# A change to a kernel

A Trainium2 kernel in raw Bass. Each change is traced through the code before it is run; then its result is given, and at the end why.

## The inputs

From the reference program:

~~~python
D_MODEL = 1024
BATCH = 1
SEQ = 512
DEPTH = 2
GRID_W = 64
CTX_LEN = 256
CHUNK = 128
A_HEADS = 4
A_HEAD_DIM = 128
A_W = A_HEADS * A_HEAD_DIM
B_GROUPS = 4
B_GROUP_DIM = 128
B_W = B_GROUPS * B_GROUP_DIM
AB_IN = 3 * A_W + 2 * B_W
AB_OUT = A_W + B_W
C_HEADS = 16
C_KV_HEADS = 4
C_GROUP = C_HEADS // C_KV_HEADS
C_HEAD_DIM = 64
C_Q_W = C_HEADS * C_HEAD_DIM
C_KV_W = C_KV_HEADS * C_HEAD_DIM
C_IN = 2 * C_Q_W + 2 * C_KV_W
WINDOW = 128
Q_BLOCK = 128
ROPE_BASE = 10000.0
NORM_EPS = 1e-6
NEG_INF = -1e30
N_EVEN = (DEPTH + 1) // 2
N_ODD = DEPTH // 2
DEPTH_2 = 1
N_META = 16
SSD_HEAD_DIM = 64
SSD_INNER = D_MODEL
SSD_HEADS = SSD_INNER // SSD_HEAD_DIM
SSD_GROUPS = 2
SSD_STATE = 128
SSD_CONV = 4
SB_HEAD_DIM = 64
SB_WIDTH = D_MODEL
SB_HEADS = SB_WIDTH // SB_HEAD_DIM
MIX_WIDTH = SSD_INNER + SB_WIDTH
D_FF = 256 * ((8 * D_MODEL // 3 + 255) // 256)
FFN_CONV = 3
EPS = 1e-6
XBC_WIDTH = SSD_INNER + 2 * SSD_GROUPS * SSD_STATE
OFF_Z = 0
OFF_XBC = OFF_Z + SSD_INNER
def setup_inputs(seed=0):
    out = dict(first_inputs(seed))
    for name, value in second_inputs(seed + 1).items():
        if name != "x":
            out[name + "_2"] = value
    return out
def setup_inputs(seed=0):
    import zlib
    import numpy as np
    out = dict(_drawn_inputs(seed))
    spreads = {}
    factors = {'ctx': 2.9,
     'norm_g': 5.743,
     'v_norm_g': 8.0,
     'spatial_b': 8.0,
     'sink_logit': 8.0,
     'ssd_conv_b_2': 6.845,
     'ffn_conv_b_2': 8.0}
    for name, (base, spread) in spreads.items():
        noise = np.random.default_rng([zlib.crc32(name.encode()), seed]).standard_normal(out[name].shape)
        drawn = base * np.exp(spread * noise) if base else spread * noise
        out[name] = __import__('jax').numpy.asarray(drawn.astype(out[name].dtype))
    for name, factor in factors.items():
        out[name] = (out[name] * factor).astype(out[name].dtype)
    return out
~~~

## The kernel

This version passes the check below. Parts that the changes do not touch are left out, as marked.

~~~python
from contextlib import ExitStack
import numpy as np
import concourse.bass as bass
from concourse import mybir
ALU = mybir.AluOpType
ACT = mybir.ActivationFunctionType
AX = mybir.AxisListType
F32 = mybir.dt.float32
F32R = mybir.dt.float32r
P = 128
D = 1024
KC = D // P
# ... lines 13 to 18 left out
TP = PAD + T2
NT = TP // P
# ... lines 21 to 81 left out
    before = np.where(r[None, :] < r[:, None], 0.0, NEG)
# ... lines 83 to 103 left out
def two_blocks(nc, x, c, ctx, c_ctx, norm_g, ada_w, ada_b, w_in_ab, v_norm_g, spatial_w, spatial_b,
# ... lines 105 to 109 left out
    with stack:
# ... lines 111 to 130 left out
        before = sb("before", [P, P])
# ... lines 132 to 208 left out
        v_sb, sb_relu, sb_neg, sb_sum, sb_wT = plan(
            ("v_sb", [P, 2, NT, P]), ("sb_relu", [P, SB_BUFS, T2]), ("sb_neg", [P, SB_BUFS, T2]),
            ("sb_sum", [P, SB_BUFS, T2]), ("sb_wT", [P, SB_BUFS, NT, P]), start=mixer)
# ... lines 212 to 223 left out
            return ps[:, 512 * b:512 * (b + n)]
        gemm_ps = [bank(0, 2), bank(2, 2)]
        pair_ps = [bank(4, 2), bank(6, 2)]
        def sem(name):
            return stack.enter_context(nc.semaphore(name))
        names = """vec_in x_in consts_in small_in dft_in vec_turned cols_ready cond_ready x_turned x_ready
            vec2_in ada_rows rows_taken rows_turned ada1_in ada_acc ada_sums mod_ready mod1_ready gate1_ready fill_ready raw0 raw1 split_half split slab_done evac0 evac1 slab_taken
            sq sq_used ssq std rstd rstd_rows hp op_hi op_ready norm_done
            v_turned v_stat v_std v_ready sw_turned sw_ready spatial ya_ready ch_dft pq_ready seq_dft yb_ready
            rope_ready vtok_turned vtok_ready att_in scores nmax sink_ready sink_col exps recips p_turned p_copied p_last att_out att_rows att_gate
            conv_in conv_done dt_e dt_l dt_ready chunk_in chunk_turned chunk_sums chunk_scaled chunk_b chunk_acs dec_in dec_ready
            chunk_e seg_ready seg_e ssd_operands ssd_y ssd_state ssd_used
            z_evac seg_sub z_silu gated rows_kept sb_evac sb_vt sb_v sb_scores sb_in sb_l sb_d sb_wr sb_wt sb_wc sb_o sb_y
            normed gate_conv gelu ffn_f ffn_hi out_turned out_ready out_ready_act stored
            pe_gate act_gate act_steps dve_steps pool_steps""".split()
        s = {n: sem("s_" + n) for n in names}
        s_ada_first = [sem(f"s_ada_first{j}") for j in range(ADA_FIRST)]
        s_ada_in = [sem(f"s_ada_in{j}") for j in range(ADA_RING)]
        s_raw = [s["raw0"], s["raw1"]]
        s_evac = [s["evac0"], s["evac1"]]
        SMALL = 16 * 5
        def col(name, k, n=1):
            i = COL[name] + k
            return cols[:, i // P, i % P:i % P + n]
        def ada_rows_at(j):
            return bank(7 if j % 2 == 0 else 3)[0:2, :]
        def block_done(name, n):
            return SLAB0[name] + n * PER[name]
        def all_evacuated(eng, name):
            last = BLOCK0[name] + SLABS[name] // PER[name]
            eng.wait_ge(s_evac[0], 1 + (last + 1) // 2)
            eng.wait_ge(s_evac[1], 1 + last // 2)
        def seg2(ap):
            return ap.rearrange("p (h n) -> p h n", h=2)[:, :, 0:HALF]
        def two(ap):
            return ap.rearrange("p (h n) -> p h n", h=2)
        SEG_X = [(0, S)]
        SEG_XC = [(0, S), (S, CTX)]
        SEG_2 = [(0, HALF), (HALF, HALF)]
        TILES_XC = [(t * P, P) for t in range(SX // P)]
        TILES_X = TILES_XC[:S // P]
        TILES_2 = [(0, META)] + [(META + t * P, P) for t in range(S // P)]
        def lat(k):
            return xT[:, k, META:T2]
        NORMS = {
            "l0": (0, TILES_XC, 0, sq0, hp0), "l1": (1, TILES_XC, 0, sq1, hp1),
            "final": (2, TILES_X, 0, sq1, hp1), "pre": (3, TILES_2, PAD, sq2, hp2),
            "ssd": (4, TILES_2, PAD, sq2, hp2), "sbn": (5, TILES_2, PAD, sq2, hp2),
            "post": (6, TILES_2, PAD, sq2, hp2), "ffn": (7, TILES_2, PAD, sq3, hp3),
            "fin": (8, TILES_2, PAD, sq4, hp4)}
        HP0 = {"l0": 0, "l1": 8, "pre": 16, "ssd": 24, "sbn": 32, "ffn": 40}
        def norm_sources(name, k):
            if name in ("l0", "l1"):
                layer = int(name[1])
                return [(lat(k), 0, S, modg[:, layer, 0, k:k + 1], mod[:, 24 * layer + k, 0:1]),
                        (ctxT[:, k, :], S, CTX, modg[:, layer, 1, k:k + 1], mod[:, 24 * layer + k, 1:2])]
            if name == "final":
                return [(lat(k), 0, S, col("final_g", k), None)]
            src, gain = {"pre": (xT[:, k, :], "mix_pre"), "ssd": (zs[:, k, PAD:TP], "ssd_norm"),
                         "sbn": (ysb[:, k, :], "sb_norm"), "post": (mixT[:, k, :], "mix_post"),
                         "ffn": (xT[:, k, :], "ffn_pre"), "fin": (fT[:, k, :], "ffn_post")}[name]
            return [(src, 0, T2, col(gain, k), None)]
        OPERAND = {"l0": (op_hi, op_lo, 0), "l1": (op_hi, op_lo, 0), "pre": (xn_hi, xn_lo, 0),
                   "ssd": (ys_hi, ys_lo, 0), "sbn": (xn_hi, xn_lo, 0), "ffn": (u_hi, u_lo, 0)}
        def rstd_rows(name, c0, n):
            base = NORMS[name][2]
            return pair_ps[0][:, base + c0:base + c0 + n]
        def y0_chunk(k):
            return zT[:, k if k < 4 else 8 + k, :]
        def att_lat(n):
            lo, hi = max(n - 1, 0), min(n + 1, S // P - 1)
            return lo, hi - lo + 1
        STEPS = [(g, c2, n) for g in range(4) for c2 in range(2) for n in range(S // P)]
        NS = len(STEPS)
        PER_PAIR = S // P
        def att_scores(par, w):
            return pair_ps[par][:, CTX - 1:S + w]
        def att_out(st):
            return bank(2 + st % 2)[:, 0:P]
        def att_rows(st):
# ... lines 304 to 310 stand in the diff
        def sb_unit(u):
            m, v = divmod(u, len(SBU))
            par, blk = SBU[v]
            if blk == 0:
                return m, par, blk, 2 * 32, 0, META, u % SB_BUFS
            return m, par, blk, P, META + (blk - 1) * P, META + blk * P, u % SB_BUFS
        def sb_out(u):
            m, v = divmod(u, len(SBU))
            return NT * m + (v + 1) // 2
        def sb_outputs(u):
            return u % len(SBU) % 2 == 0
        SB_CHUNKS = {0: 4, 2: 3, 3: 3, 4: 2, 5: 3, 6: 3, 7: 2, 8: 4, 9: 4,
# ... lines 323 to 329 stand in the diff
            _n = 1 if sb_unit(_u)[5] <= 512 else 2
            _turn += _u % SBN in SB_GAPS
            assert _turn % 6 + _n <= 6
            SB_BANKS.append((2 + _turn % 6, _n))
            _held = [(_turn + _j) % 6 for _j in range(_n)]
            SB_HELD[_u % SBN] = sorted({_holder[_j] - _u // SBN * SBN for _j in _held if _j in _holder})
            _holder.update({_j: _u for _j in _held})
            _turn += _n
        assert _turn % 6 == 0
        def sb_bank(u):
            return bank(*SB_BANKS[u % SBN])
        def sb_key0(u):
            return S - META if SB_BANKS[u % SBN][1] == 2 else 0
        def sb_tile(u, t):
            return t * P if t == 0 or SB_BANKS[u % SBN][1] == 1 else S + (t - 1) * P
        def sb_live(i, u):
            return u < SBN and not (u < 0 and isinstance(i, int) and i == 0)
        def sb_wait(eng, what, per, i, n):
            if not isinstance(i, int) or per * i + n > 0:
                eng.wait_ge(s[what], n + per * i)
        def sb_scored(u, last):
            return u < SBN or u == SBN and not last
        def sb_steps(last):
            return SBN + (SB_SKEW if last else 0)
        block = stack.enter_context(nc.Block())
        @block.sync
        def _(sp):
            for tile, rows in ((0, [(norm_g, "norm_g"), (ada_b, "ada_b"), (c, "c"), (c_ctx, "c_ctx"),
                                    (final_g, "final_g"), (mix_pre_g_2, "mix_pre"), (ssd_norm_g_2, "ssd_norm"),
                                    (sb_norm_g_2, "sb_norm"), (mix_post_g_2, "mix_post")]),
                               (1, [(ssd_conv_w_2, "conv_w"), (ssd_conv_b_2, "conv_b"), (ffn_conv_b_2, "ffn_b"),
                                    (ffn_pre_g_2, "ffn_pre"), (ffn_post_g_2, "ffn_post"), (v_norm_g, "v_norm")]),
                               (2, [(ffn_conv_w_2, "ffn_w")])):
                if tile == 1:
                    sp.dma_start(ident[:, :], consts[:, 0:P]).then_inc(s["consts_in"], 16)
                    ada0 = ada_w[0].rearrange("(k p) n -> p k n", p=P)
                    def ada_slab(j):
                        sp.dma_start(ada_first[:, j % 3, :, :], ada0[:, :, j * 4 * P:(j + 1) * 4 * P])\
                          .then_inc(s_ada_first[j], 16)
                    ada_slab(0)
                    sp.dma_start(x_in[:, :, :], x.rearrange("(t p) d -> p t d", p=P)).then_inc(s["x_in"], 16)
                    sp.dma_start(ctx_in[:, :, :], ctx.rearrange("(t p) d -> p t d", p=P)).then_inc(s["x_in"], 16)
                    sp.dma_start(meta_in[:, :], meta_tokens_2).then_inc(s["x_in"], 16)
                    ada_slab(1)
                    ada_slab(2)
                    sp.wait_ge(s["ada_rows"], 1)
                    ada_slab(3)
                for src, name in rows:
                    n = src.shape[0] // P
                    r = COL[name] - P * tile
                    flat = src.rearrange("(k p) -> k p", p=P)
                    sp.dma_start(vec_in[r:r + n, tile, :], flat).then_inc(s["vec2_in" if tile else "vec_in"], 16)
            for name, dst in (("tri", tri), ("at_or_after", at_or_after),
                              ("at_or_before", at_or_before), ("before", before), ("before_meta", before_meta)):
                f = CONST_FIRST[name]
                sp.dma_start(dst[:, :], consts[:, f:f + dst.shape[1]]).then_inc(s["consts_in"], 16)
            sp.dma_start(sink[:, :], sink_logit.partition_broadcast(P)).then_inc(s["small_in"], 16)
            sp.dma_start(a_log[:, :], ssd_a_log_2.partition_broadcast(P)).then_inc(s["small_in"], 16)
            sp.dma_start(dt_bias[0:16, 0:1], ssd_dt_bias_2.rearrange("(h o) -> h o", o=1),
                         allow_slow_non_contiguous=True).then_inc(s["small_in"], 16)
            d_by_half = ssd_d_2.rearrange("(k h) -> h k", h=2)
            for h in range(2):
                sp.dma_start(skip[HEAD * h:HEAD * h + HEAD, :], d_by_half[h].partition_broadcast(HEAD),
                             allow_slow_non_contiguous=True).then_inc(s["consts_in"], 16)
            def cols_of(w):
                return w.rearrange("(k p) n -> p k n", p=P)
            def stream(name, src, begin=0, end=None, beside=None):
                u = 2 if SLABS[name] % 2 == 0 else 1
                g0 = SLAB0[name]
                def load(i, j):
                    if not (isinstance(i, int) and g0 + j + u * i < 2):
                        sp.wait_ge(s["split"], g0 + j - 1 + u * i)
                    sp.dma_start(raw[:, (g0 + j) % 2, :, :], src(i, j)).then_inc(s_raw[(g0 + j) % 2], 16)
                def step(i):
                    for j in range(u):
                        load(i, j)
                    if beside:
                        beside(i)
                end = SLABS[name] // u if end is None else end
                if end - begin == 1:
# ... lines 410 to 549 left out
        def _(act):
# ... lines 551 to 753 left out
            def chunk(i, j, more):
# ... lines 755 to 762 left out
                else:
                    act.wait_ge(s["ssd_used"], NT)
# ... lines 765 to 778 left out
            with act.Fori(0, NT // 2) as i:
                for j in range(2):
                    chunk(i, j, True)
            chunk(NT // 2, 0, False)
# ... lines 783 to 786 left out
            def sb_logs(i, u):
                m, par, blk, nq, q0, nk, buf = sb_unit(u)
# ... lines 789 to 793 left out
            def sb_iteration(i, last):
                for u in range(sb_steps(last)):
                    if sb_live(i, u - 2):
                        m, par, blk, nq, q0, nk, buf = sb_unit(u - 2)
                        w_ps, a = sb_bank(u - 2), sb_tile(u - 2, 1)
                        sb_wait(act, "sb_o", 2 * NT, i, sb_out(u - 2 - SB_BUFS) + 1)
                        act.wait_ge(s["sb_wt"], SBN * i + u - 1)
                        ins = nc.scalar.copy(sb_wT[0:META, buf, 0, 0:nq], w_ps[0:META, 0:nq])
                        if blk:
                            ins = nc.scalar.copy(sb_wT[:, buf, 1:1 + blk, :].rearrange("p a n -> p (a n)"),
                                                 w_ps[:, a:a + blk * P])
# ... lines 805 to 811 left out
                    if sb_live(i, u - 1):
                        m, par, blk, nq, q0, nk, buf = sb_unit(u - 1)
# ... lines 814 to 816 left out
                    if u in SB_TAKE and (u <= len(SBU) or not last):
# ... lines 818 to 826 left out
            act.wait_ge(s["sb_y"], SB_PAIRS * NT + 1)
# ... lines 828 to 849 left out
        def _(dve):
# ... lines 851 to 1223 left out
            with dve.Fori(0, NT // 2) as i:
# ... lines 1225 to 1227 left out
                steps.end(NT // 2)
            chunk(NT // 2, 0, False)
            dve.wait_ge(s["ssd_used"], NT + 1)
# ... lines 1231 to 1236 left out
            dve.wait_ge(s["ssd_used"], NT + 1)
            dve.wait_ge(s["rows_kept"], 1)
            def sb_start(i, u):
                m, par, blk, nq, q0, nk, buf = sb_unit(u)
                neg, relu_u = (a[0:nq, buf, 0:nk] for a in (sb_neg, sb_relu))
                z_u = sb_bank(u)[0:nq, sb_key0(u):sb_key0(u) + nk]
                own, mask = (z_u[:, nk - P:nk], before) if blk else (z_u, before_meta)
# ... lines 1244 to 1250 left out
            def sb_iteration(i, last):
                for u in range(sb_steps(last)):
# ... lines 1253 to 1264 left out
                    if sb_live(i, u - SB_SKEW) and sb_outputs(u - SB_SKEW):
                        m, par, blk, nq, q0, nk, buf = sb_unit(u - SB_SKEW)
                        n = P if blk else META
                        h = sb_out(u - SB_SKEW)
                        dve.wait_ge(s["sb_o"], 2 * NT * i + h + 1)
                        o = sb_bank(u - SB_SKEW)[:, 0:n].unsqueeze(1)
                        nc.vector.tensor_copy(ysb[:, bass.ds(2 * i + m, 1), q0:q0 + n], o).then_inc(s["sb_y"], 1)
                    if sb_live(i, u - 1):
                        m, par, blk, nq, q0, nk, buf = sb_unit(u - 1)
# ... lines 1274 to 1282 left out
                    if u % len(SBU) == 1 and u < SBN:
                        m = u // len(SBU)
                        dve.wait_ge(s["sb_vt"], 2 * i + m + 1)
                        steps(nc.vector.tensor_copy(v_sb[0:META, m, 0, :], gemm_ps[0][0:META, 0:P]))
                        steps(nc.vector.tensor_copy(v_sb[:, m, 1:NT, :].rearrange("p t n -> p (t n)"),
                                                    gemm_ps[0][:, P:NT * P]))
                        steps.wait()
                        dve.sem_inc(s["sb_v"], 1)
# ... lines 1291 to 1294 left out
            with dve.Fori(1, SB_PAIRS // 2 - 1) as i:
                steps.begin(i - 1, 2 * (2 + 3 * len(SBU)))
# ... lines 1297 to 1299 left out
            dve.wait_ge(s["sb_y"], SB_PAIRS * NT + 1)
# ... lines 1301 to 1371 left out
        def _(pe):
# ... lines 1373 to 1714 left out
                pe.wait_ge(s["chunk_b"], j + 2 + 2 * i)
                for g in range(2):
                    ins = mm(pair_ps[1][:, g * S:(g + 1) * S], b_tok[:, j % 2, g * P:(g + 1) * P],
                             xdd[:, g * S:(g + 1) * S], start=True, stop=True)
                ins.then_inc(s["ssd_state"], 1)
            chunk_turn(0, 0)
            with pe.Fori(0, NT // 2) as i:
                for j in range(2):
                    chunk(i, j, True)
            chunk(NT // 2, 0, False)
            g0 = SLAB0["sb"]
            def sb_chunk(i, g, k):
                if k == 0:
                    pe.wait_ge(s["split"], g0 + 3 + g + 1 + 6 * i)
                    if g % 3:
                        pe.wait_ge(s["sb_evac"], 3 + g + 6 * i)
                    else:
                        pe.wait_ge(s["sb_v"], 1 + g // 3 + 2 * i)
                slab_chunk((g0 + 3 + g) % 2, k)
            first_chunks(-1, 0, KC // 2)
            pe.wait_ge(s["ssd_used"], NT + 1)
            sums_chunks("ssd")
            pe.wait_ge(s["rows_kept"], 1)
            def sb_scores(i, u):
                m, par, blk, nq, q0, nk, buf = sb_unit(u)
                pe.wait_ge(s["sb_evac"], 3 * m + 2 + 6 * i)
                held = [w + u // SBN * SBN for w in SB_HELD[u % SBN]]
                outputs = [w for w in held if sb_outputs(w)]
                turned = [w for w in held if not sb_outputs(w)]
                if outputs:
                    sb_wait(pe, "sb_y", 2 * NT, i, sb_out(outputs[-1]) + 2)
                if turned:
                    sb_wait(pe, "sb_wc", SBN, i, turned[-1] + 1)
                z_ps = sb_bank(u)
                if blk == 0:
                    pe.sem_inc(s["pe_gate"], 1)
                    for half in range(2):
                        h = slice(HEAD * half, HEAD * half + HEAD)
                        ins = mm(z_ps[32 * half:32 * half + 32, 0:META], qs[h, m % 2, 0:32],
                                 ks[h, m % 2, 0:META], start=True, stop=True)
                else:
                    h = slice(HEAD * par, HEAD * par + HEAD)
                    q_u = qs[h, m % 2, q0:q0 + nq]
                    if SB_BANKS[u % SBN][1] == 1:
                        ins = mm(z_ps[:, 0:nk], q_u, ks[h, m % 2, 0:nk], start=True, stop=True)
                    else:
                        mm(z_ps[:, S - META:S], q_u, ks[h, m % 2, 0:META], start=True, stop=True)
                        ins = mm(z_ps[:, S:S + blk * P], q_u, ks[h, m % 2, META:nk], start=True, stop=True)
                ins.then_inc(s["sb_scores"], 1)
            def sb_iteration(i, last):
                chunk = -4
                for u in range(sb_steps(last)):
                    chunks = SB_CHUNKS.get(u, 0) if u <= len(SBU) or not last else 0
                    for j in range(max(chunks, 1)):
                        if j < chunks:
                            sb_chunk(i, chunk // KC, chunk % KC)
                            chunk += 1
                        if j == 0 and sb_scored(u + 1, last):
                            sb_scores(i, u + 1)
                    if u % len(SBU) == 1 and u < SBN:
                        m = u // len(SBU)
                        pe.wait_ge(s["sb_evac"], 3 * m + 3 + 6 * i)
                        for t in range(NT):
                            n, c0 = (META, 0) if t == 0 else (P, META + (t - 1) * P)
                            ins = nc.tensor.transpose(gemm_ps[0][0:n, t * P:(t + 1) * P], vs[:, m, c0:c0 + n],
                                                      ident[:, :])
                        ins.then_inc(s["sb_vt"], 1)
                    if sb_live(i, u - 1):
                        m, par, blk, nq, q0, nk, buf = sb_unit(u - 1)
                        o = sb_bank(u - 1)
                        pe.wait_ge(s["sb_wr"], SBN * i + u)
                        if blk == 0:
                            pe.sem_inc(s["pe_gate"], 1)
                        for t in range(blk + 1):
                            n, c0 = (META, 0) if t == 0 else (P, META + (t - 1) * P)
                            at_ = sb_tile(u - 1, t)
                            ins = nc.tensor.transpose(o[0:n, at_:at_ + nq], sb_sum[0:nq, buf, c0:c0 + n],
                                                      ident[0:nq, 0:nq])
                        ins.then_inc(s["sb_wt"], 1)
                    if sb_live(i, u - 2) and sb_outputs(u - 2):
                        m, par, blk, nq, q0, nk, buf = sb_unit(u - 2)
                        o = sb_bank(u - 2)
                        pe.wait_ge(s["sb_wc"], SBN * i + u - 1)
                        if blk == 0:
                            pe.wait_ge(s["sb_v"], 2 * i + m + 1)
                            pe.sem_inc(s["pe_gate"], 1)
                        if blk == 0:
                            for half in range(2):
                                h = slice(HEAD * half, HEAD * half + HEAD)
                                ins = mm(o[h, 0:META], v_sb[0:META, m % 2, 0, h],
                                         sb_wT[0:META, buf, 0, 32 * half:32 * half + META], start=True, stop=True)
                        else:
                            for t in range(blk + 1):
                                n = META if t == 0 else P
                                for half in range(2):
                                    h = slice(HEAD * half, HEAD * half + HEAD)
                                    wb = (buf + half - 1) % SB_BUFS
                                    ins = mm(o[h, 0:P], v_sb[0:n, m % 2, t, h], sb_wT[0:n, wb, t, 0:nq],
                                             start=(t == 0), stop=(t == blk))
                        ins.then_inc(s["sb_o"], 1)
            sb_scores(0, 0)
            sb_iteration(0, False)
            with pe.Fori(1, SB_PAIRS // 2 - 1) as i:
                sb_iteration(i, False)
            sb_iteration(SB_PAIRS // 2 - 1, True)
            pe.wait_ge(s["sb_y"], SB_PAIRS * NT + 1)
            g0, b0 = SLAB0["wo_2"], BLOCK0["wo_2"]
            def half(i, h, jb, ready=None):
                b, j = b0 + jb, 2 * h + jb
                if h == 0:
                    pe.wait_ge(s_evac[b % 2], 1 + b // 2 + i)
                pe.wait_ge(s["split"], g0 + j + 1 + 4 * i)
                hi, lo = ((ys_hi, ys_lo), (xn_hi, xn_lo))[h]
                slot = (g0 + j) % 2
                products(gemm_ps[b % 2], hi, lo, w_hi[:, slot, :, :], w_lo[:, slot, :, :], KC, 0, SEG_2, h == 0, h == 1,
                         ready=ready)
            pe.wait_ge(s["op_ready"], OP_DONE["ssd"])
            half(0, 0, 0)
            half(0, 0, 1)
            sums_end("sbn")
            half(0, 1, 0, ready=OP_DONE["ssd"])
            half(0, 1, 1)
            with pe.Fori(1, KC // 2) as i:
                for j in range(4):
                    half(i, j // 2, j % 2)
            sums_end("post")
            gemm("up", u_hi, u_lo, SEG_2, ready=OP_DONE["sbn"], beside=lambda: sums_end("ffn"))
            gemm("down", f_hi, f_lo, SEG_2, ready=OP_DONE["ffn"], cuts=DOWN)
            sums_end("fin")
            for first in range(0, S // P, 2):
                for k in range(KC):
                    pe.wait_ge(s["norm_done"], 16 + (k + 1 if first == 0 else KC))
                    for t in range(first, first + 2):
                        ins = nc.tensor.transpose((gemm_ps + pair_ps)[t][:, k * P:(k + 1) * P],
                                                  xT[:, k, META + t * P:META + (t + 1) * P], ident[:, :])
                        if k == KC - 1:
                            ins.then_inc(s["out_turned"], 1)
INPUTS = ["x", "c", "ctx", "c_ctx", "norm_g", "ada_w", "ada_b", "w_in_ab", "v_norm_g", "spatial_w", "spatial_b",
          "w_out_ab", "w_in_c", "sink_logit", "w_out_c", "final_g", "meta_tokens_2", "mix_pre_g_2", "w_in_2",
          "ssd_conv_w_2", "ssd_conv_b_2", "ssd_dt_bias_2", "ssd_a_log_2", "ssd_d_2", "ssd_norm_g_2",
          "sb_norm_g_2", "w_out_2", "mix_post_g_2", "ffn_pre_g_2", "w_up_2", "ffn_conv_w_2", "ffn_conv_b_2",
          "w_down_2", "ffn_post_g_2"]
FLAT = {"c", "c_ctx", "norm_g", "ada_b", "v_norm_g", "spatial_b", "sink_logit", "final_g", "mix_pre_g_2",
        "ssd_conv_w_2", "ssd_conv_b_2", "ssd_dt_bias_2", "ssd_a_log_2", "ssd_d_2", "ssd_norm_g_2", "sb_norm_g_2",
        "mix_post_g_2", "ffn_pre_g_2", "ffn_conv_w_2", "ffn_conv_b_2", "ffn_post_g_2"}
def kernel(**inputs):
    import concourse.bacc as bacc
    from concourse.bass_utils import run_bass_kernel_spmd
    nc = bacc.Bacc("TRN2", target_bir_lowering=False, num_devices=1)
    nc, arrays = build(nc, inputs)
    r = run_bass_kernel_spmd(nc, [arrays], core_ids=[0])
    return r.results[0]["out_dram"].reshape(1, S, D)
def build(nc, inputs):
    arrays, args = {}, []
    for name in INPUTS:
        a = np.ascontiguousarray(inputs[name])
        if name in FLAT:
            a = a.reshape(-1)
        elif name not in ("ada_w", "meta_tokens_2"):
            a = a.reshape(a.shape[1:])
        arrays[f"in_{name}"] = a
        args.append(nc.dram_tensor(f"in_{name}", a.shape, F32, kind="ExternalInput").ap())
    arrays["consts"] = shape_constants()[0]
    args.append(nc.dram_tensor("consts", arrays["consts"].shape, F32, kind="ExternalInput").ap())
    args.append(nc.dram_tensor("out_dram", (S, D), F32, kind="ExternalOutput").ap())
    two_blocks(nc, *args)
    return nc, arrays
~~~

## The check

Each version is built for the chip and then run in the instruction-level simulator with its race detector on. The run must end, and the outputs must be finite and agree with the reference within bounds. A version can fail by a data race, a semaphore race, a deadlock, NaN or inf, wrong values, a read of memory that it has not written, or a refusal by the build. The simulator fills memory that was never written with NaN and refuses most reads of bytes that still belong to an earlier tile.

## Change 1, to the kernel above

~~~diff
--- before.py
+++ after.py
@@ -304,7 +304,7 @@
             return bank(2 + st % 2)[:, P:2 * P]
         def att_lasts(u):
             return sum(att_lat(STEPS[w // 2][2])[1] == 3 for w in range(u))
-        SBU = [(0, 0)] + [(par, blk) for blk in range(1, NT) for par in range(2)]
+        SBU = [(0, 0)] + [(par, blk) for blk in range(NT - 1, 0, -1) for par in range(2)]
         SBN = 2 * len(SBU)
         SB_PAIRS = 8
         SB_SKEW = 3
@@ -323,7 +323,7 @@
                      11: 3, 12: 3, 13: 2, 14: 3, 15: 3, 16: 2, 17: 4}
         SB_TAKE = {0: (0, 2, -1), 4: (1, 0, 0), 7: (1, 1, 1), 9: (1, 2, 2), 13: (0, 0, 3), 16: (0, 1, 4)}
         SB_NORM = [6, 15]
-        SB_GAPS = (12, 14)
+        SB_GAPS = (16, 17)
         SB_BANKS, SB_HELD = [], [[] for _ in range(SBN)]
         _turn, _holder = 0, {}
         for _u in range(2 * SBN):
~~~

### Trace

1. Hunk one reverses the block order in `SBU`: `(0,0)` stays at index 0, then blk 4,4,3,3,2,2,1,1 with par 0,1 inside each. It touches `sb_unit` (blk, q0, nk) and therefore slices of z, `sb_wT` and `ysb`. Hunk two moves `SB_GAPS` to (16, 17), which touches `SB_BANKS` and `SB_HELD`, that is PSUM banks 2 to 7.

2. Sizes: T2 = 528 and NT = 5, so 9 units per head pair and SBN = 18, as before. `sb_unit(_u)[5] <= 512` gives nk = 16, 144, 272, 400 one bank and 528 two. The two-bank units move from 7, 8, 16, 17 to 1, 2, 10, 11.

3. Do the builder asserts hold? Slots (bank minus 2): u0 0; u1 1-2; u2 3-4; u3 5; u4 0; u5 1; u6 2; u7 3; u8 4; u9 5; u10 0-1; u11 2-3; u12 4; u13 5; u14 0; u15 1; u16, after a gap from 2, 3; u17, after a gap from 4, 5. The turn ends at 24. No pair straddles slot 5 and 24 % 6 is 0, so both asserts hold.

4. Could a new holder be too recent, giving a deadlock? The PE issues `sb_scores(i, u + 1)` at step u before the transposes of u-1 and the output of u-2. Thus unit w may depend on a turned unit no later than w-3 and an output unit no later than w-4. Odd local indices are turned only; even ones output.

5. Steady holders: u0 from -4 turned; u1 from -3 and -7 outputs; u2 from -2 and -6 turned; u3 from -1 output; u4 from 0 output; u5 and u6 from 1 turned; u7 and u8 from 2 output; u9 from 3 turned; u10 from 4 output and 5 turned; u11 from 6 output and 7 turned; u12 from 8 output; u13 from 9 output; u14 and u15 from 10 turned; u16 from 11 output; u17 from 13 output. The shortest distance is 4 for either kind, so the PE order does not close a cycle.

6. Are the counts right? u1 in iteration i: `sb_out(-3) + 2` = -5+3+2 = 0, so it waits 10i. That output is number 8 of the previous ten, and with the offset of one that the final `SB_PAIRS * NT + 1` implies, `sb_y` is then 10(i-1)+10 = 10i. It matches. u11 waits for output 6 and turned 7 separately.

7. First trip: u3 waits `sb_y` >= 1, while u2 takes banks 5 and 6 with n = -1, skipped. Formerly bank 6 came at u4, behind `sb_y` >= 1. Is something from the scan still in bank 6? The PE waits `ssd_used` NT + 1 and `rows_kept` before any score; the visible scan writes to bank 6 are `ssd_state` in `pair_ps[1]`, and the norm rows lie in banks 4 and 5. The origin of the first `sb_y` increment is left out, so a residual doubt stays here.

8. Does pairing survive? The output of a par 1 unit uses `wb = (buf + half - 1) % SB_BUFS`, the preceding unit's buffer for half 0 and its own for half 1. In the new list par 0 of the same blk always precedes par 1, and index 0 is still blk 0. `sb_out` depends on the index alone, so `sb_wT` reuse is unchanged.

9. Operands early in the pair: blk 4 at u1 reads all 528 keys and queries. `sb_evac` >= 3m+2 precedes every unit. V is awaited at blk 0's output, `sb_v` >= 2i+m+1, which precedes the blk 4 output on the PE.

10. Two-bank layout: scores run from 496 to 1024, split at 512 into two matmuls, each inside a bank. Transposes go to 0 and 512 onwards; the copy of t >= 1 reads from `a` = 512. A one-bank blk 3 unit ends its transposes at column 512, exactly the bank. The skipped gap slots are simply unused. Every `q0` from 0 to 400 is written once.

11. DVE and ACT order: the output copy of w-4 comes at DVE step w-1, and the weight copy of w-3 opens ACT step w-1; both need only scores already issued. Next phase waits for `sb_y` 41.

12. The riskiest new access is u2's first write into bank 6, closed as far as printed by `pe.wait_ge(s["ssd_used"], NT + 1)`. The rest is recomputed by `SB_HELD`. The forecast is a pass.

Verdict before the run: it passes the check (chance of passing: 77 in 100).

### Result

The version passed the check. It also gave the right result on a Trainium2 chip.

## Why change 1 passed

A near version deadlocked:

~~~text
DeadlockException: Deadlock detected!
simulate(): machine quiescent with 12 timeline(s) still parked — deadlock:
  Core 0: PE waits for DVE, DVE waits for PE.
  The program has branches, so an instruction said to be still to come may never run.
  Core 0: PE is stuck at I-10829 (EventSemaphore, just before kernel.py:1762): s_sb_y (Sem203) is 4 and must be >= 5. DVE I-4844 (TensorCopy, kernel.py:1272) would add 1, but comes 3 instructions after I-4838, where DVE is stuck; 26 more instructions would add to it.
[cut]
~~~

From that version to this one:

~~~diff
--- before.py
+++ after.py
@@ -305,5 +305,5 @@
         def att_lasts(u):
             return sum(att_lat(STEPS[w // 2][2])[1] == 3 for w in range(u))
-        SBU = [(par, blk) for blk in range(NT - 1, 0, -1) for par in range(2)] + [(0, 0)]
+        SBU = [(0, 0)] + [(par, blk) for blk in range(NT - 1, 0, -1) for par in range(2)]
         SBN = 2 * len(SBU)
         SB_PAIRS = 8
@@ -317,13 +317,12 @@
         def sb_out(u):
             m, v = divmod(u, len(SBU))
-            return NT * m + v // 2
+            return NT * m + (v + 1) // 2
         def sb_outputs(u):
-            v = u % len(SBU)
-            return v % 2 == 1 or SBU[v][1] == 0
+            return u % len(SBU) % 2 == 0
         SB_CHUNKS = {0: 4, 2: 3, 3: 3, 4: 2, 5: 3, 6: 3, 7: 2, 8: 4, 9: 4,
                      11: 3, 12: 3, 13: 2, 14: 3, 15: 3, 16: 2, 17: 4}
         SB_TAKE = {0: (0, 2, -1), 4: (1, 0, 0), 7: (1, 1, 1), 9: (1, 2, 2), 13: (0, 0, 3), 16: (0, 1, 4)}
         SB_NORM = [6, 15]
-        SB_GAPS = (9, 17)
+        SB_GAPS = (16, 17)
         SB_BANKS, SB_HELD = [], [[] for _ in range(SBN)]
         _turn, _holder = 0, {}
@@ -1797,8 +1796,8 @@
                         o = sb_bank(u - 2)
                         pe.wait_ge(s["sb_wc"], SBN * i + u - 1)
-                        if (u - 2) % len(SBU) == 1:
+                        if blk == 0:
                             pe.wait_ge(s["sb_v"], 2 * i + m + 1)
+                            pe.sem_inc(s["pe_gate"], 1)
                         if blk == 0:
-                            pe.sem_inc(s["pe_gate"], 1)
                             for half in range(2):
                                 h = slice(HEAD * half, HEAD * half + HEAD)
~~~

The change could most easily have broken bank reuse. At PE step u, `sb_scores(i, u + 1)` is issued before the output matmuls of unit u-2. Unit w may therefore wait on an output unit no later than w-4; waiting on w-3 asks the PE for work it has yet to issue.

`SB_GAPS = (16, 17)` with the new `SBU` keeps every holder in `SB_HELD` at least four units back, so `sb_wait(pe, "sb_y", 2 * NT, i, sb_out(outputs[-1]) + 2)` can always be met. That rule comes from the code's issue order.

The near version put `(0, 0)` last and used `SB_GAPS = (9, 17)`. Its u9 takes slots 0-1 and u10 slots 2-3, held by u6 and u7. There u7 is an output unit with `sb_out` 3, so u10 waits for 3 + 2 = 5: the message's "is 4 and must be >= 5". The matmuls of u7 come after that wait in the same PE step 9, so the DVE copy that would add 1 cannot run. What the DVE itself awaits is not named; likely the scores of u10, since the copy comes 3 instructions after the stall while its own `sb_o` wait stands directly before it.

In the passing version u10 is held by u4 (output) and u5 (turned), and u11 by u6 (output) and u7 (turned).

The trace in hindsight. The forecast was right. Steps 4 and 5 decided it: the limits w-3 for turned and w-4 for output units, and the full holder list, whose recount gives the same shortest distance of 4. Neither is false. Step 9 misstates one detail that decides nothing: a blk 4 unit reads all 528 keys but only 128 queries, from `q0` = 400. Step 6 also recounts: u1 waits 10i, and output index 8 of the previous iteration yields 10(i-1) + 10. Step 7's doubt, the unwaited first use of bank 6 by u2 and the unprinted first `sb_y` increment, rested on left-out lines; the simulator pass found no race there, and the chip gave the right result. Step 11 leaned partly on left-out DVE and ACT lines.

To carry over. When a change reorders units that rotate through PSUM banks, recompute each unit's previous holders and compare the distance with the point where the in-order PE issues the holder's last work relative to the wait.
